# Rework of the semaphore waits and the tensor-engine issue order in a gather, cumulative-sum and projection kernel

A Trainium2 kernel in Tile, reviewed for correctness before it was run.

## The reference

~~~python
import numpy as np
def setup_inputs():
    B, S, N, D = (16, 4096, 2048, 512)
    return {'x': np.random.randn(B, S, D).astype(np.float32), 'indices': np.sort(np.stack([np.random.choice(S, N, replace=False) for _ in range(B)]), axis=1).astype(np.int64), 'w': np.random.randn(D, D).astype(np.float32)}
def reference(x, indices, w):
    B, S, D = x.shape
    N = indices.shape[1]
    b_idx = np.arange(B)[:, None]
    gathered = x[b_idx, indices, :].copy()
    cs = np.cumsum(gathered, axis=1)
    return np.matmul(cs, w).astype(np.float32)
import numpy as _np_drawn
_drawn = setup_inputs
def setup_inputs():
    _np_drawn.random.seed(137565180)
    return _drawn()
~~~

## The kernel before

This version passed the check below.

~~~python
from contextlib import ExitStack
import concourse.bass as bass
import concourse.tile as tile
from concourse import bass_utils, mybir
from concourse._compat import with_exitstack
P = 128
FP32 = mybir.dt.float32
FP16 = mybir.dt.float16
U32 = mybir.dt.uint32
class Lane:
    def __init__(self, eng):
        self.eng = eng
        self.seen = {}
    def need(self, sem, value):
        if value > 0 and self.seen.get(sem.num, 0) < value:
            self.eng.wait_ge(sem, value)
            self.seen[sem.num] = value
@with_exitstack
def kernel_body(
    ctx: ExitStack,
    tc: tile.TileContext,
    x: bass.AP,
    indices: bass.AP,
    w: bass.AP,
    out: bass.AP,
):
    nc = tc.nc
    B, S, D = x.shape
    N = indices.shape[1]
    R = 2
    Q = P // R
    DC = D // P
    NT = N // P
    T = B * NT
    G = T // R
    GB = NT // R
    KI = T // P
    FIRST = 2 * R
    NG = 16
    NH = 4
    NA = 4
    NB = 2
    NC = 4
    NO = 8
    LOOP = 4
    AH = 2
    assert D == 512 and N % (R * P) == 0 and T % P == 0
    x_flat = x.rearrange("b s d -> (b s) d")
    const = ctx.enter_context(tc.tile_pool(name="const", bufs=1))
    ps = ctx.enter_context(tc.tile_pool(name="ps", bufs=1, space=bass.MemoryType.PSUM))
    idx_first = const.tile([P, FIRST, 2], U32)
    idx64 = const.tile([P, KI, 2 * P], U32)
    idxf = const.tile([P, KI, P], FP32)
    idxg = const.tile([P, KI, P], U32)
    w32 = const.tile([P, DC, D], FP32)
    w16 = const.tile([P, DC, D], FP16)
    ut = const.tile([P, R, Q], FP16)
    ident = const.tile([P, P], FP32)
    zeros = const.tile([P, D], FP16)
    spare = const.tile([P, 1], FP16)
    g32 = [const.tile([P, R, D], FP32, name=f"g32_{i}") for i in range(NG // R)]
    g16 = [const.tile([P, R, D], FP16, name=f"g16_{i}") for i in range(NH)]
    cst = [const.tile([P, DC, R, P], FP16, name=f"cst{i}") for i in range(NC)]
    ob = [const.tile([P, R, D], FP32, name=f"ob{i}") for i in range(NO)]
    pa = [ps.tile([P, DC, R, Q], FP32, name=f"pa{i}") for i in range(NA)]
    pb = [ps.tile([P, R, D], FP32, name=f"pb{i}") for i in range(NB)]
    ctx.enter_context(tc.tile_critical(no_gpsimd_drain=True))
    def sem(name):
        return tc.alloc_semaphore(name)
    s_z, s_ut, s_wc, s_if, s_pt, s_prep, s_c0, s_c1 = (
        sem(f"s_{n}") for n in ("z", "ut", "wc", "if", "pt", "prep", "c0", "c1")
    )
    s_first = [sem(f"s_first{k}") for k in range(2)]
    s_w = [sem(f"s_w{c}") for c in range(DC)]
    s_idx = [sem(f"s_idx{k}") for k in range(KI)]
    s_el = [sem(f"s_el{j}") for j in range(R)]
    s_ol = [sem(f"s_ol{j}") for j in range(R)]
    s_g = [sem(f"s_g{i}") for i in range(NG)]
    s_o = [sem(f"s_o{i}") for i in range(NO)]
    s_c = sem("s_c")
    s_a = sem("s_a")
    s_d = sem("s_d")
    s_b = sem("s_b")
    s_e = sem("s_e")
    pool, pe, dve, act, sp = (
        Lane(e) for e in (nc.gpsimd, nc.tensor, nc.vector, nc.scalar, nc.sync)
    )
    def gather(t):
        g, r = divmod(t, R)
        if g >= NG // R:
            pool.need(s_c0, R)
            pool.need(s_c, g - NG // R)
        if t < FIRST:
            pool.need(s_first[g], 16)
            ap = idx_first[:, t, 0:1]
        else:
            pool.need(s_prep, t // P + 1)
            ap = idxg[:, t // P, t % P : t % P + 1]
        nc.gpsimd.indirect_dma_start(
            out=g32[g % (NG // R)][:, r, :],
            out_offset=None,
            in_=x_flat,
            in_offset=bass.IndirectOffsetOnAxis(ap=ap, axis=0),
            element_offset=(t // NT) * S * D,
        ).then_inc(s_g[t % NG], 16)
    def cast(g):
        for t in range(R * g, R * g + R):
            act.need(s_g[t % NG], 16 * (t // NG + 1))
        act.need(s_a, R * (g - NH + 1))
        nc.scalar.copy(out=g16[g % NH][:], in_=g32[g % (NG // R)][:]).then_inc(s_c, 1)
    def cast_tile(t, done):
        g, r = divmod(t, R)
        act.need(s_g[t % NG], 16 * (t // NG + 1))
        act.need(s_a, R * (g - NH + 1))
        nc.scalar.copy(out=g16[g % NH][:, r], in_=g32[g % (NG // R)][:, r]).then_inc(done, 1)
    def sums(t, first=0):
        g, r = divmod(t, R)
        if isinstance(first, int):
            if g in (0, G - 1):
                pe.need(s_c1 if g else s_c0, r + 1)
            else:
                pe.need(s_c, g)
            pe.need(s_ut, 4)
            pe.need(s_d, t - NA + 1)
        elif r == 0:
            nc.tensor.wait_ge(s_c, first + g)
        for c in range(DC):
            mm = nc.tensor.matmul(
                out=pa[t % NA][:, c],
                lhsT=g16[g % NH][:, r, c * P : (c + 1) * P],
                rhs=ut[:],
                start=(c == 0),
                stop=(c == DC - 1),
            )
        mm.then_inc(s_a, 1)
    def carry(t):
        g, r = divmod(t, R)
        dve.need(s_b, R * (g - NC + 1))
        dve.need(s_a, t + 1)
        dst = cst[g % NC][:, :, :, r * Q : (r + 1) * Q]
        if t % NT == 0:
            nc.vector.tensor_copy(out=dst, in_=pa[t % NA][:]).then_inc(s_d, 1)
            return
        e = (r - 1) % R
        last = cst[(t - 1) // R % NC][:, :, R - 1, e * Q + Q - 1 : e * Q + Q]
        dve.need(s_d, t)
        nc.vector.tensor_tensor(
            out=dst,
            in0=pa[t % NA][:],
            in1=last.unsqueeze(2).broadcast_to([P, DC, R, Q]),
            op=mybir.AluOpType.add,
        ).then_inc(s_d, 1)
    def project(g, j, first=0):
        if isinstance(first, int):
            pe.need(s_wc, DC)
            pe.need(s_d, R * (g + 1))
            pe.need(s_e, g - NB + 1)
        elif j == 0:
            nc.tensor.wait_ge(s_d, R * first + R * (g + 1))
            nc.tensor.wait_ge(s_e, first + (g - NB + 1))
        for c in range(DC):
            mm = nc.tensor.matmul(
                out=pb[g % NB][:, j],
                lhsT=cst[g % NC][:, c, j, :],
                rhs=w16[:, c, :],
                start=(c == 0),
                stop=(c == DC - 1),
            )
        mm.then_inc(s_b, 1)
    def drain(g):
        act.need(s_o[g % NO], 16 * (g // NO))
        act.need(s_b, R * (g + 1))
        nc.scalar.copy(out=ob[g % NO][:], in_=pb[g % NB][:]).then_inc(s_e, 1)
    def store(g):
        b, h = divmod(g, GB)
        dst = out[b, h * R * P : (h + 1) * R * P, :].rearrange("(p j) d -> p j d", j=R)
        sp.need(s_e, g + 1)
        nc.sync.dma_start(out=dst, in_=ob[g % NO][:]).then_inc(s_o[g % NO], 16)
    def drain_last(j, lane, copy):
        g = G - 1
        lane.need(s_o[g % NO], 16 * (g // NO))
        lane.need(s_b, R * g + j + 1)
        copy(out=ob[g % NO][:, j], in_=pb[g % NB][:, j]).then_inc(s_el[j], 1)
    def store_last():
        b, h = divmod(G - 1, GB)
        dst = out[b, h * R * P : (h + 1) * R * P, :].rearrange("(p j) d -> p j d", j=R)
        for j in range(R):
            sp.need(s_el[j], 1)
            nc.sync.dma_start(out=dst[:, j], in_=ob[(G - 1) % NO][:, j]).then_inc(s_ol[j], 16)
    with nc.allow_non_contiguous_dma(reason="a few indices, one per partition"):
        for k, eng in enumerate((nc.sync, nc.scalar)):
            t = k * R
            eng.dma_start(
                out=idx_first[:, t : t + R, :],
                in_=indices[0, t * P : (t + R) * P]
                .bitcast(U32)
                .rearrange("(t p w) -> p t w", p=P, w=2),
            ).then_inc(s_first[k], 16)
    idx_rows = indices.bitcast(U32).rearrange("b (t q) -> (b t) q", q=2 * P)
    for k in range(KI):
        nc.sync.dma_start(
            out=idx64[:, k, :], in_=idx_rows[k * P : (k + 1) * P, :]
        ).then_inc(s_idx[k], 16)
    for c in range(DC):
        nc.sync.dma_start(out=w32[:, c, :], in_=w[c * P : (c + 1) * P, :]).then_inc(s_w[c], 16)
    for g in range(G - 1):
        store(g)
    store_last()
    for g in range(G - NO, G - 1):
        sp.need(s_o[g % NO], 16 * (g // NO + 1))
    for j in range(R):
        sp.need(s_ol[j], 16)
    nc.gpsimd.memset(ident[:], 1.0).then_inc(s_ut, 1)
    nc.gpsimd.memset(ut[:], 1.0).then_inc(s_ut, 1)
    pool.need(s_ut, 2)
    nc.gpsimd.affine_select(
        out=ident[:],
        in_=ident[:],
        compare_op=mybir.AluOpType.is_equal,
        fill=0.0,
        base=0,
        pattern=[[-1, P]],
        channel_multiplier=1,
    ).then_inc(s_ut, 1)
    nc.gpsimd.affine_select(
        out=ut[:],
        in_=ut[:],
        compare_op=mybir.AluOpType.is_ge,
        fill=0.0,
        base=0,
        pattern=[[1, R], [R, Q]],
        channel_multiplier=-1,
    ).then_inc(s_ut, 1)
    for t in range(T):
        gather(t)
    nc.gpsimd.drain()
    def busy(n):
        pe.need(s_z, 1)
        for _ in range(n):
            nc.tensor.matmul(
                out=pb[NB - 1][:, R - 1], lhsT=zeros[:, :P], rhs=zeros[:], start=True, stop=True
            )
    nc.vector.memset(zeros[:], 0.0).then_inc(s_z, 1)
    for k in range(KI):
        dve.need(s_idx[k], 16)
        nc.vector.tensor_copy(out=idxf[:, k, :], in_=idx64[:, k, 0::2]).then_inc(s_if, 1)
    busy(9)
    for k in range(KI):
        pe.need(s_ut, 3)
        pe.need(s_if, k + 1)
        nc.tensor.transpose(
            out=pb[k % NB][:, 0, :P], in_=idxf[:, k, :], identity=ident[:]
        ).then_inc(s_pt, 1)
    busy(10)
    for k in range(KI):
        dve.need(s_pt, k + 1)
        nc.vector.tensor_copy(out=idxg[:, k, :], in_=pb[k % NB][:, 0, :P]).then_inc(s_prep, 1)
    for c in range(DC // 2, DC):
        dve.need(s_w[c], 16)
        nc.vector.tensor_copy(out=w16[:, c, :], in_=w32[:, c, :]).then_inc(s_wc, 1)
    for t in range(T):
        carry(t)
    drain_last(0, dve, nc.vector.tensor_copy)
    def step(g, first=0):
        for j in range(R):
            project(g, j, first)
            if not isinstance(first, int) or g + AH < G:
                sums(R * (g + AH) + j, first)
    for t in range(R):
        sums(t)
    pe.need(s_prep, KI)
    for j in range(R):
        project(0, j)
        sums(R + j)
    for t in range(2 * R, R * (AH + 1)):
        sums(t)
    for g in range(1, LOOP):
        step(g)
    with nc.tensor.Fori(LOOP, G - LOOP, LOOP) as first:
        for g in range(LOOP):
            step(g, first)
    for g in range(G - LOOP, G - AH - 1):
        step(g)
    project(G - 3, 0)
    project(G - 3, 1)
    sums(T - 2)
    project(G - 2, 0)
    sums(T - 1)
    project(G - 2, 1)
    project(G - 1, 0)
    project(G - 1, 1)
    act.need(s_z, 1)
    nc.scalar.copy(out=spare[:], in_=zeros[:, :1])
    for c in range(DC // 2):
        act.need(s_w[c], 16)
        nc.scalar.copy(out=w16[:, c, :], in_=w32[:, c, :]).then_inc(s_wc, 1)
    for t in range(R):
        cast_tile(t, s_c0)
    for g in range(1, AH + 1):
        cast(g)
    for g in range(G - 1):
        if g + AH + 1 < G - 1:
            cast(g + AH + 1)
        elif g + AH + 1 == G - 1:
            for t in range(T - R, T):
                cast_tile(t, s_c1)
        drain(g)
    drain_last(1, act, nc.scalar.copy)
_INS = ['x', 'indices', 'w']
_OUTS = [((16, 2048, 512), 'float32')]
def kernel(**inputs):
    import numpy as _np
    import concourse.bacc as _bacc
    import concourse.tile as _tile
    from concourse import mybir as _mybir
    from concourse.bass_utils import run_bass_kernel_spmd as _run
    nc = _bacc.Bacc("TRN2", target_bir_lowering=False, num_devices=1)
    arrays, args = {}, []
    for name in _INS:
        a = _np.ascontiguousarray(inputs[name])
        if a.dtype.kind in "iu":
            a = a.astype(_np.int64)
        arrays[f"in_{name}_dram"] = a
        args.append(nc.dram_tensor(f"in_{name}_dram", a.shape, _mybir.dt.from_np(a.dtype), kind="ExternalInput").ap())
    for i, (shape, dtype) in enumerate(_OUTS):
        dt = _mybir.dt.from_np(_np.dtype(dtype))
        args.append(nc.dram_tensor(f"out_{i}_dram", shape, dt, kind="ExternalOutput").ap())
    with _tile.TileContext(nc) as tc:
        kernel_body(tc, *args)
    r = _run(nc, [arrays], core_ids=[0])
    got = tuple(r.results[0][f"out_{i}_dram"] for i in range(len(_OUTS)))
    return got[0]
~~~

## The change

The change trims the synchronisation of a hand-scheduled pipeline. The runtime loop on the tensor engine is replaced by a full unroll. Each group's `sums` is issued ahead of the `project` it travels with, so that one wait can cover several buffers and the direct waits for free `g16`, `cst` and `pb` slots can go. `s_b` now counts once per group except in the last, one-time waits are hoisted out of the helpers, and the second batch of warm-up matmuls is cut from 10 to 5.

~~~diff
--- before.py
+++ after.py
@@ -41,9 +41,8 @@
     NA = 4
     NB = 2
     NC = 4
     NO = 8
-    LOOP = 4
     AH = 2
     assert D == 512 and N % (R * P) == 0 and T % P == 0
     x_flat = x.rearrange("b s d -> (b s) d")
     const = ctx.enter_context(tc.tile_pool(name="const", bufs=1))
@@ -105,26 +104,20 @@
         ).then_inc(s_g[t % NG], 16)
     def cast(g):
         for t in range(R * g, R * g + R):
             act.need(s_g[t % NG], 16 * (t // NG + 1))
-        act.need(s_a, R * (g - NH + 1))
         nc.scalar.copy(out=g16[g % NH][:], in_=g32[g % (NG // R)][:]).then_inc(s_c, 1)
     def cast_tile(t, done):
         g, r = divmod(t, R)
         act.need(s_g[t % NG], 16 * (t // NG + 1))
-        act.need(s_a, R * (g - NH + 1))
         nc.scalar.copy(out=g16[g % NH][:, r], in_=g32[g % (NG // R)][:, r]).then_inc(done, 1)
-    def sums(t, first=0):
+    def sums(t):
         g, r = divmod(t, R)
-        if isinstance(first, int):
-            if g in (0, G - 1):
-                pe.need(s_c1 if g else s_c0, r + 1)
-            else:
-                pe.need(s_c, g)
-            pe.need(s_ut, 4)
-            pe.need(s_d, t - NA + 1)
-        elif r == 0:
-            nc.tensor.wait_ge(s_c, first + g)
+        if g in (0, G - 1):
+            pe.need(s_c1 if g else s_c0, r + 1)
+        else:
+            pe.need(s_c, g)
+        pe.need(s_d, t - NA + 1)
         for c in range(DC):
             mm = nc.tensor.matmul(
                 out=pa[t % NA][:, c],
                 lhsT=g16[g % NH][:, r, c * P : (c + 1) * P],
@@ -134,9 +127,8 @@
             )
         mm.then_inc(s_a, 1)
     def carry(t):
         g, r = divmod(t, R)
-        dve.need(s_b, R * (g - NC + 1))
         dve.need(s_a, t + 1)
         dst = cst[g % NC][:, :, :, r * Q : (r + 1) * Q]
         if t % NT == 0:
             nc.vector.tensor_copy(out=dst, in_=pa[t % NA][:]).then_inc(s_d, 1)
@@ -149,28 +141,22 @@
             in0=pa[t % NA][:],
             in1=last.unsqueeze(2).broadcast_to([P, DC, R, Q]),
             op=mybir.AluOpType.add,
         ).then_inc(s_d, 1)
-    def project(g, j, first=0):
-        if isinstance(first, int):
-            pe.need(s_wc, DC)
-            pe.need(s_d, R * (g + 1))
-            pe.need(s_e, g - NB + 1)
-        elif j == 0:
-            nc.tensor.wait_ge(s_d, R * first + R * (g + 1))
-            nc.tensor.wait_ge(s_e, first + (g - NB + 1))
+    def project(g, j):
+        pe.need(s_d, min(R * (g + 1) + j, T))
         for c in range(DC):
             mm = nc.tensor.matmul(
                 out=pb[g % NB][:, j],
                 lhsT=cst[g % NC][:, c, j, :],
                 rhs=w16[:, c, :],
                 start=(c == 0),
                 stop=(c == DC - 1),
             )
-        mm.then_inc(s_b, 1)
+        if j == R - 1 or g == G - 1:
+            mm.then_inc(s_b, 1)
     def drain(g):
-        act.need(s_o[g % NO], 16 * (g // NO))
-        act.need(s_b, R * (g + 1))
+        act.need(s_b, g + 1)
         nc.scalar.copy(out=ob[g % NO][:], in_=pb[g % NB][:]).then_inc(s_e, 1)
     def store(g):
         b, h = divmod(g, GB)
         dst = out[b, h * R * P : (h + 1) * R * P, :].rearrange("(p j) d -> p j d", j=R)
@@ -178,9 +164,9 @@
         nc.sync.dma_start(out=dst, in_=ob[g % NO][:]).then_inc(s_o[g % NO], 16)
     def drain_last(j, lane, copy):
         g = G - 1
         lane.need(s_o[g % NO], 16 * (g // NO))
-        lane.need(s_b, R * g + j + 1)
+        lane.need(s_b, g + j + 1)
         copy(out=ob[g % NO][:, j], in_=pb[g % NB][:, j]).then_inc(s_el[j], 1)
     def store_last():
         b, h = divmod(G - 1, GB)
         dst = out[b, h * R * P : (h + 1) * R * P, :].rearrange("(p j) d -> p j d", j=R)
@@ -250,9 +236,9 @@
         pe.need(s_if, k + 1)
         nc.tensor.transpose(
             out=pb[k % NB][:, 0, :P], in_=idxf[:, k, :], identity=ident[:]
         ).then_inc(s_pt, 1)
-    busy(10)
+    busy(5)
     for k in range(KI):
         dve.need(s_pt, k + 1)
         nc.vector.tensor_copy(out=idxg[:, k, :], in_=pb[k % NB][:, 0, :P]).then_inc(s_prep, 1)
     for c in range(DC // 2, DC):
@@ -260,28 +246,22 @@
         nc.vector.tensor_copy(out=w16[:, c, :], in_=w32[:, c, :]).then_inc(s_wc, 1)
     for t in range(T):
         carry(t)
     drain_last(0, dve, nc.vector.tensor_copy)
-    def step(g, first=0):
-        for j in range(R):
-            project(g, j, first)
-            if not isinstance(first, int) or g + AH < G:
-                sums(R * (g + AH) + j, first)
+    pe.need(s_ut, 4)
     for t in range(R):
         sums(t)
     pe.need(s_prep, KI)
+    pe.need(s_wc, DC)
     for j in range(R):
         project(0, j)
         sums(R + j)
     for t in range(2 * R, R * (AH + 1)):
         sums(t)
-    for g in range(1, LOOP):
-        step(g)
-    with nc.tensor.Fori(LOOP, G - LOOP, LOOP) as first:
-        for g in range(LOOP):
-            step(g, first)
-    for g in range(G - LOOP, G - AH - 1):
-        step(g)
+    for g in range(1, G - AH - 1):
+        for j in range(R):
+            sums(R * (g + AH) + j)
+            project(g, j)
     project(G - 3, 0)
     project(G - 3, 1)
     sums(T - 2)
     project(G - 2, 0)
@@ -298,8 +278,9 @@
         cast_tile(t, s_c0)
     for g in range(1, AH + 1):
         cast(g)
     for g in range(G - 1):
+        act.need(s_o[g % NO], 16 * (g // NO))
         if g + AH + 1 < G - 1:
             cast(g + AH + 1)
         elif g + AH + 1 == G - 1:
             for t in range(T - R, T):
~~~

## The check

The check is the build for the chip, then a run in the instruction-level simulator with its race detector on. The run must end, and the outputs must be finite and agree with the reference within bounds. The ways it can end:

A. it passes
B. a data race: two accesses to the same memory (SBUF, PSUM or DRAM) that nothing orders, a PSUM bank conflict among them
C. a semaphore race: a wait that different increments can meet, or an increment or clear that is not ordered with a wait and can change what the wait sees
D. deadlock or hang: instructions wait on each other for ever, whether the build finds the cycle, the simulator stops, or the run times out
E. NaN or inf turns up in an output or on the way
F. wrong values: finite, but they differ from the reference by more than the check allows
G. a read of memory that was never written or still holds another tile's data, or an access out of bounds
H. the build refuses the kernel: no space, an operand or instruction that the hardware rules do not allow, or a check of the builder such as low-precision accumulation
I. the chip stops the program with an error

## The review, before the run

Constants: T=256 tiles, G=128 groups, R=2, NH=4, NA=4, NB=2, NC=4, NO=8, AH=2. `pa` takes four PSUM banks and `pb` takes 2×2, so all eight are in use. Everything is inside `tile_critical`, so only the written semaphores and each engine's own order count. Four direct waits were removed, and each needs an indirect replacement.

**`g16` reuse (`s_a` wait removed from `cast`).** ACT issues `cast(g+3)` after `drain(g-1)`, which waits `s_b >= g`, so `project(g-1,1)` is done. The sums of group g-1 precede it on PE, and the Trainium skill's TensorE page says matmuls complete in program order. Slot (g+3)%4 equals (g-1)%4. Safe, including `cast_tile` for group 127, which follows `drain(123)`.

**`cst` reuse (`s_b` wait removed from `carry`).** `carry(2h)` waits for `sums(2h)`, which PE issues after `project(h-3,1)`. The slot's last reader was `project(h-4)`. Safe, tail included: `sums(254)` follows `project(125)`, and `project(123)` was needed.

**`pa` reuse.** `pe.need(s_d, t - NA + 1)` is kept. Safe.

**`s_b` counts.** Groups 0..126 give one increment each, and group 127 gives two. `drain(g)` waits g+1. `drain_last` waits 128 and 129. Correct.

**`s_d` wait in `project`.** `min(R * (g + 1) + j, T)` covers both halves of `cst[g%4]`. For j=1 it also waits for `carry(2g+2)`, whose sums are already issued: `project(0,1)` needs `sums(2)`, `project(125,1)` needs `sums(252)`, and `project(126,1)` needs `sums(254)`. No deadlock.

**`ob` reuse.** The `s_o` wait now stands before `cast(g+3)`. It asks for `store(g-8)`, which depends only on an earlier drain. No cycle.

**Hoisted waits.** `s_ut` precedes the first `sums`. `s_wc` and `s_prep` precede the first `project`. Safe.

**`pb` reuse (`pe.need(s_e, g - NB + 1)` removed).** `project(g)` overwrites `pb[g%2]`, which `drain(g-2)` reads on ACT. The replacement is `sums(2(g+2))`, issued just before `project(g,0)`. It waits `s_c >= g+2`, and ACT issues `cast(g+2)` after `drain(g-2)`. For g=2, `sums(8)` needs `cast(4)`, which follows `drain(0)`. For g=124, `sums(252)` needs `cast(126)`, which follows `drain(122)`. The loop body is exactly covered, with no slack.

The tail does not follow the loop's pattern. It still reads `project(G - 3, 0)`, `project(G - 3, 1)`, `sums(T - 2)`.
- `project(125,0)` overwrites `pb[1]` and needs `drain(123)`. The newest cast PE has waited for is `cast(126)`, which ACT issues before `drain(123)`. The other wait, `s_d >= 252`, leads only to older sums and casts. Nothing orders the two.
- `project(126,0)` overwrites `pb[0]` and needs `drain(124)`. `sums(254)` waits for `cast_tile(254)`, which ACT issues before `drain(124)`. This is also unordered.
- `project(127)` needs `drain(125)`. `sums(255)` and `s_d >= 256` reach back only to `drain(123)`. This is also unordered.

No line on PE now waits on `s_e`; only SP does, in `store`.

The middle case can go wrong in practice. If gather 255 arrives late, ACT waits in `cast_tile(255)` with `drain(124)` queued behind it. PE meanwhile runs `sums(254)` and overwrites `pb[0]`. The Trainium skill's PSUM page adds that a TensorE write and a ScalarE read in one bank and quadrant at once is a collision error, not a stall. Even where timing spaces the accesses apart, a detector that looks for ordering should report the pair.

Shapes, dtypes, start flags and index paths are unchanged. `busy(5)` affects timing only.

Least trust: the hand-written tail after the unrolled loop, on `pb`.

A 6%, B 87%, C 1%, D 1%, E 0.5%, F 2%, G 1%, H 1%, I 0.5%.

Forecast: B

## The result

The version failed with a data race.

~~~text
PsumBankConflict: PSUM bank conflict (core 0): PE WRITE(pb1_100) and the earlier Activation READ(pb1_100) both use PSUM bank 6, partitions 0-31, and nothing orders them: the earlier instruction is Activation instruction #256 and engine PE is only synchronized with Activation instructions through #255. Two engines may not access one 2048-byte PSUM bank within the same 32-partition quadrant at the same time, reads included and whether or not their bytes overlap (here partitions 0-127 on Activation and 0-127 on PE): the bank is one single-ported RAM per partition and the hardware does not arbitrate. On trn2 the NEFF runs to completion and NRT reports TRAINIUM_NC_ERROR_TYPE_PSUM_COLLISION (NRT_EXEC_COMPLETED_WITH_ERR, code 1004), a colliding read can return corrupted data and a colliding Activation or DVE write is mostly dropped; measured for every pairing of a PE write, an Activation read or write and a DVE read or write in one block, clean across quadrants and across banks. Order the two with a semaphore wait, or put them on different banks. (neuron-cc's scheduler fences such pairs, in a pass concourse does not run; Tile serializes the accesses to each PSUM bank.)
Prior Instruction I-5251 : ACT TensorCopy wait:S[s_b]>=124 out=[dt.float32@ob3_90_set:[[1024, 128], [1, 1024]]] in=[dt.float32@pb1_100_set:[[1024, 128], [1, 1024]]]  update:S[s_e]++1
Current Instruction I-4462 :  PE Matmult wait:S[s_d]>=252 out=[dt.float32@pb1_100_set:[[1024, 128], [1, 512]]] in=[dt.float16@w16_66_set:[[2048, 128], [1, 512]], dt.float16@cst1_84_set:[[1024, 128], [1, 128]]] start_tensor_calc=True stop_tensor_calc=False tile_size=(128, 128) tile_position=(0, 0) 
~~~

## The repair

A later version passed the same check. Against the failing version:

~~~diff
--- before.py
+++ after.py
@@ -261,12 +261,15 @@
         for j in range(R):
             sums(R * (g + AH) + j)
             project(g, j)
+    pe.need(s_e, G - NB - 2)
     project(G - 3, 0)
     project(G - 3, 1)
     sums(T - 2)
+    pe.need(s_e, G - NB - 1)
     project(G - 2, 0)
     sums(T - 1)
     project(G - 2, 1)
+    pe.need(s_e, G - NB)
     project(G - 1, 0)
     project(G - 1, 1)
     act.need(s_z, 1)
~~~

## Which parts matter

Each of these was run through the same check:

- only the part of the repair at lines 264 to 264 (from `project(G - 3, 0)`) of the failing version: failed with a data race ("PsumBankConflict: PSUM bank conflict (core 0): Activation READ(pb0_99) and the earlier PE WRITE(pb0_99) both use PSUM bank 4, partitions 0-31, and nothing orders them: the earlier instruction is PE instruction #2048 and engine Activation is only synchronized with PE instructions through #2032. Two engines may not access one 2048-byte PSUM bank within the same 32-partition quadrant at the same time, reads included and whether or not their bytes overlap (here partitions 0-127 on PE and 0-127 on Activation): the bank is one single-ported RAM per partition a")
- only the part of the repair at lines 267 to 267 (from `project(G - 2, 0)`) of the failing version: failed with a data race, as before
- only the part of the repair at lines 270 to 270 (from `project(G - 1, 0)`) of the failing version: failed with a data race, as before
- the repair without its part at lines 264 to 264 (from `project(G - 3, 0)`) of the failing version: failed with a data race, as before
- the repair without its part at lines 267 to 267 (from `project(G - 2, 0)`) of the failing version: failed with a data race ("PsumBankConflict: PSUM bank conflict (core 0): Activation READ(pb0_99) and the earlier PE WRITE(pb0_99) both use PSUM bank 4, partitions 0-31, and nothing orders them: the earlier instruction is PE instruction #2048 and engine Activation is only synchronized with PE instructions through #2032. Two engines may not access one 2048-byte PSUM bank within the same 32-partition quadrant at the same time, reads included and whether or not their bytes overlap (here partitions 0-127 on PE and 0-127 on Activation): the bank is one single-ported RAM per partition a")
- the repair without its part at lines 270 to 270 (from `project(G - 1, 0)`) of the failing version: failed with a data race, as before

## Why

The fault is the removal of `pe.need(s_e, g - NB + 1)` from `project`, together with the hand-written tail. That wait kept PE from overwriting `pb[g % NB]` before ACT's `drain(g-2)` had copied it out.

In the loop `for g in range(1, G - AH - 1)`, another chain replaces it. `sums(R * (g + AH) + j)` is issued before `project(g, j)` and waits on `s_c` for `cast(g+2)`. ACT issues that cast one instruction after `drain(g-2)`. The cover is exact for g=2 to 124.

The tail starts with `project(G - 3, 0)` and puts no `sums` in front of it. With G=128 this is `project(125,0)`, which writes `pb[1]` and needs `drain(123)` to be over. The newest cast PE has waited for is `cast(126)`, through `sums(252)`. ACT issues `cast(126)` just before `drain(123)`.

The message matches. `wait:S[s_d]>=252` is `min(2*126 + 0, 256)`, so the current instruction belongs to `project(125,0)`. `wait:S[s_b]>=124` with `ob3` is `drain(123)`, since 123 % 8 = 3. Counted without bare waits, ACT has 8 instructions before its last loop: one DMA start, the `spare` copy, two `w16` copies, two `cast_tile` and two `cast`. Trips g=0 to 122 add 246. That makes `cast(126)` #255 and `drain(123)` #256, the two numbers printed.

The next site is `project(126,0)` on `pb[0]`, which needs `drain(124)`. `sums(254)` waits only for `cast_tile(254)`, and ACT issues `cast_tile(255)` and then `drain(124)` after it. The run with only the wait at line 264 shows this case. PE has 9+2+5=16 instructions before the first `sums`, and then four per `sums` or `project` call. #2032 is the last matmul of `project(124,1)`, which brings `s_b` to 125, the value `drain(124)` waits for. #2048 is the last matmul of `project(126,0)`. The message calls the PE write the earlier access, so the overwrite preceded the read that should have come first.

The third site is `project(127,0)` on `pb[1]`, which needs `drain(125)`. `sums(255)` and `s_d >= 256` lead back on ACT only to `cast_tile(255)`, which stands before `drain(124)`.

The repair adds `pe.need(s_e, ...)` with 124, 125 and 126 before `project(125)`, `project(126)` and `project(127)`. `s_e` gains one per drain, so these values mean that drains 123, 124 and 125 are complete. They are the values the old helper gave for these groups. This is a cure: each wait makes PE wait for the read itself. Each wait alone fails, and so does leaving out any one, so all three are needed.

The repaired version passed with everything else unchanged. The dropped `s_a` and `s_b` waits, the new `s_b` count, the moved `s_o`, `s_ut` and `s_wc` waits, the new `s_d` threshold, `busy(5)` and the unrolled loop therefore did not have to be undone, and the check found no fault in them.

The message of the run without the third wait is not printed, so naming `project(127)` and `drain(125)` there rests on the code. Moving `sums(T - 2)` ahead of `project(G - 3, 0)` would order the first site too, because `cast_tile(254)` follows `drain(123)` (not run). It could not help the other two, since no cast follows `drain(124)` or `drain(125)`.

## On a chip

Yes, it can do harm. The tool message and the Trainium skill's PSUM page both say that a TensorE write and a ScalarE read in one bank and quadrant at once end in `PSUM_COLLISION` (status 1004) and that the read can return wrong data, and by the code PE may also overwrite `pb` before the drain has read it, which would store another group's rows. How often a chip's timing would hit either case is not shown.

## The review in hindsight

The review was right in letter, buffer and place. The deciding step was to ask, for each removed wait, what replaces it, and then to test the replacement on the tail separately: "The tail does not follow the loop's pattern."

For `project(125,0)` it worked out that "The newest cast PE has waited for is `cast(126)`, which ACT issues before `drain(123)`." The tool reported that very pair as Activation #255 and #256.

It listed all three sites, and the part runs show that each of the three waits is needed. Its scenario for the middle site, in which PE "runs `sums(254)` and overwrites `pb[0]`" while `drain(124)` is queued behind `cast_tile(255)`, agrees with the run that had only the first wait. There the PE write was the earlier access. That run does not show whether a late gather was the cause.

The dropped waits it called safe, on `g16` and `cst`, stayed dropped in the version that passed.

## What to carry to other kernels

When a direct wait for a free buffer is replaced by a chain through another engine's program order, check the chain at every call site, above all in the prologue and the hand-written tail. Here the chain ran drain, later cast, later `sums`, and it broke at the first `project` that had no `sums` in front of it waiting for a cast later than the needed drain. A chain that reaches the instruction just before the needed one does not order the needed one, so name the last instruction the waiter has really seen. For PSUM, check the accesses of any two engines, reads against reads included, by bank and quadrant.
